# A change to a kernel

A Trainium2 kernel in raw Bass. Each change is traced through the code before it is run; then its result is given, and at the end why.

## The inputs

From the reference program:

~~~python
D_MODEL = 1024
BATCH = 1
SEQ = 1024
DEPTH = 2
N_MIXERS = 2
N_LAYERS_A = (DEPTH + 1) // 2
N_LAYERS_B = DEPTH // 2
CHUNK = 64
EPS = 1e-6
GDN_HEADS = 8
GDN_DK = 128
GDN_DV = 128
GDN_CONV = 4
GDN_QK = GDN_HEADS * GDN_DK
GDN_V = GDN_HEADS * GDN_DV
GDN_QKV = 2 * GDN_QK + GDN_V
GDN_IN = 2 * GDN_QK + 2 * GDN_V + 2 * GDN_HEADS
GLA_HEADS = 4
GLA_DK = D_MODEL // 2 // GLA_HEADS
GLA_DV = D_MODEL // GLA_HEADS
GLA_GATE_RANK = 16
GLA_TAU = 16.0
GLA_K = GLA_HEADS * GLA_DK
GLA_V = GLA_HEADS * GLA_DV
GLA_IN = 2 * GLA_K + 2 * GLA_V + GLA_GATE_RANK
D_FF = 2816
FFN_CONV = 3
kernel_name = "hybrid_gdn_gla_convglu_sandwich"
_drawn_inputs = setup_inputs
def setup_inputs(seed: int = 0) -> dict:
    key = jax.random.key(seed)
    ks = jax.random.split(key, 20)
    f32 = jnp.float32
    nrm = lambda k, shape, scale: jax.random.normal(k, shape, f32) * scale
    gain = lambda k, shape: 1.0 + 0.05 * jax.random.normal(k, shape, f32)
    dt = jnp.exp(jax.random.uniform(ks[4], (N_LAYERS_A, GDN_HEADS), f32,
                                    np.log(1e-3), np.log(1e-1)))
    return {
        "x": jax.random.normal(ks[0], (BATCH, SEQ, D_MODEL), f32),
        "gdn_w_in": nrm(ks[1], (N_LAYERS_A, D_MODEL, GDN_IN), D_MODEL ** -0.5),
        "gdn_conv_w": nrm(ks[2], (N_LAYERS_A, GDN_CONV, GDN_QKV), GDN_CONV ** -0.5),
        "gdn_a_log": jnp.log(jax.random.uniform(ks[3], (N_LAYERS_A, GDN_HEADS), f32, 1.0, 16.0)),
        "gdn_dt_bias": dt + jnp.log(-jnp.expm1(-dt)),
        "gdn_o_norm": gain(ks[5], (N_LAYERS_A, GDN_DV)),
        "gdn_w_out": nrm(ks[6], (N_LAYERS_A, GDN_V, D_MODEL), GDN_V ** -0.5),
        "gla_w_in": nrm(ks[7], (N_LAYERS_B, D_MODEL, GLA_IN), D_MODEL ** -0.5),
        "gla_w_gate_up": nrm(ks[8], (N_LAYERS_B, GLA_GATE_RANK, GLA_K), GLA_GATE_RANK ** -0.5),
        "gla_gate_bias": nrm(ks[9], (N_LAYERS_B, GLA_K), 0.1),
        "gla_o_norm": gain(ks[10], (N_LAYERS_B, GLA_DV)),
        "gla_w_out": nrm(ks[11], (N_LAYERS_B, GLA_V, D_MODEL), GLA_V ** -0.5),
        "mix_pre_norm": gain(ks[12], (DEPTH, D_MODEL)),
        "mix_post_norm": gain(ks[13], (DEPTH, D_MODEL)),
        "ffn_pre_norm": gain(ks[14], (DEPTH, D_MODEL)),
        "ffn_post_norm": gain(ks[15], (DEPTH, D_MODEL)),
        "ffn_w_up": nrm(ks[16], (DEPTH, D_MODEL, 2 * D_FF), D_MODEL ** -0.5),
        "ffn_conv_w": nrm(ks[17], (DEPTH, FFN_CONV, 2 * D_FF), FFN_CONV ** -0.5),
        "ffn_w_down": nrm(ks[18], (DEPTH, D_FF, D_MODEL), D_FF ** -0.5),
    }
def setup_inputs(seed=0):
    import zlib
    import numpy as np
    out = dict(_drawn_inputs(seed))
    spreads = {}
    factors = {}
    for name, (base, spread) in spreads.items():
        noise = np.random.default_rng([zlib.crc32(name.encode()), seed]).standard_normal(out[name].shape)
        drawn = base * np.exp(spread * noise) if base else spread * noise
        out[name] = __import__('jax').numpy.asarray(drawn.astype(out[name].dtype))
    for name, factor in factors.items():
        out[name] = (out[name] * factor).astype(out[name].dtype)
    return out
~~~

## The kernel

This version passes the check below. Parts that the changes do not touch are left out, as marked.

~~~python
import math
from contextlib import ExitStack
import concourse.bass as bass
from concourse import mybir
P = 128
T = 1024
D = 1024
KT = D // P
NT = T // P
HALF = 512
EPS = 1e-6
F32 = mybir.dt.float32
# ... lines 13 to 50 left out
class FirstWeight:
# ... lines 52 to 61 left out
    def high(self, act):
        act.wait_ge(self.s_raw, 16)
        act.activation(self.w_hi[:, :], self.raw[:, :], ACT.Copy).then_inc(self.s_hi, 1)
# ... lines 65 to 74 left out
def ffn(nc, ctx, layer, w_up, conv_w, w_down, x_hi, x_lo, acc, ahead):
# ... lines 76 to 93 left out
    s_silu = sem("gate_activated")
# ... lines 95 to 132 left out
    def gpsimd(pool):
        def split(g, c):
            pool.wait_ge(s_hi, 6 * g + c + 1)
            k = slot(c)
            pool.tensor_tensor(w_lo[k][:, :], raw[k][:, :], w_hi[k][:, :].bitcast(F32), ALU.subtract) \
                .then_inc(s_lo, 1)
# ... lines 139 to 142 left out
    def scalar(act):
        def high(g, c):
            act.wait_ge(s_raw[slot(c)], 16 * turn(g, c) + 16)
            if isinstance(g, int):
                if c >= RING:
                    act.wait_ge(s_up, c - RING + 1)
            elif c in (3, 4):
                act.wait_ge(s_bank, 2 * NT * g)
            else:
                act.wait_ge(s_up, 4 * g + (0, 1, 2, None, None, 3)[c])
            act.activation(w_hi[slot(c)][:, :], raw[slot(c)][:, :], ACT.Copy).then_inc(s_hi, 1)
        def silu(g, j):
            act.wait_ge(s_conv, 4 * g + 2 * j + 1)
            act.activation(gate[:, :], gate[:, :], ACT.Silu).then_inc(s_silu, 1)
# ... lines 157 to 181 left out
    def add_down(dve, g, start, stop):
        for b in range(start, stop):
            dve.wait_ge(s_bank, 2 * NT * g + b + 1)
            part = acc[:, b // 2, (b % 2) * HALF:(b % 2 + 1) * HALF]
            dve.tensor_tensor(part, down_ps[b % 4][:, :], part, ALU.add).then_inc(s_free, 1)
    def add_tile(dve, c, s):
        for half in range(2):
            dve.wait_ge(s_bank, 2 * NT * (GROUPS - 1) + 2 * c + half + 1)
            part = acc[:, bass.ds(c, 1), half * HALF:(half + 1) * HALF].rearrange("p a d -> p (a d)")
            dve.tensor_tensor(part, down_ps[2 * s + half][:, :], part, ALU.add).then_inc(s_free, 1)
    def vector(dve):
        def conv(g, k, out, down=None):
# ... lines 194 to 205 left out
            dve.scalar_tensor_tensor(out=out[:, 2:T], in0=src[:, 0:T - 2], scalar=w[:, 0, 0:1],
                                     in1=out[:, 2:T], op0=ALU.mult, op1=ALU.add).then_inc(s_conv, 1)
        def hidden(g, j, down=None):
# ... lines 209 to 212 left out
            dve.wait_ge(s_silu, 2 * g + j + 1)
# ... lines 214 to 275 left out
    return dict(sync=sync, gpsimd=gpsimd, scalar=scalar, vector=vector, tensor=tensor, down_tile=down_tile,
                add_tile=add_tile, added=s_free, added_before=4 + 2 * NT * (GROUPS - 1),
                turned=[p[:, :].rearrange("p (k t) -> p k t", k=KT) for p in up_ps], squares=gate)
def token_pass(nc, tag, consts, x_in, x_out, post_gain, pre_gain, x_hi, x_lo, acc=None, lead=None,
               mixed=None, w_out=None):
    ident, eps = consts["ident"], consts["eps"]
    ctx = ExitStack()
    with ctx:
# ... lines 284 to 292 left out
        turned = lead["turned"] if lead else [ps(f"{n_}turned{i}", [P, KT, P]) for i in range(2)]
# ... lines 294 to 304 left out
        if w_out is not None:
# ... lines 306 to 317 left out
            s_m = sem("m_product_done")
# ... lines 319 to 329 left out
        def steps(engine, step, unrolled=False):
# ... lines 331 to 391 left out
        def _(act):
            def mixed_high(i, s):
                act.wait_ge(s_oraw[s], 16 * i + 16)
                if not first(i):
                    act.wait_ge(s_m, i * 2 + s - 1)
                act.activation(o_hi[s][:, :, :], o_raw[s][:, :, :], ACT.Copy).then_inc(s_ohi, 1)
            def m_deviation(i, s):
                if w_out is not None:
                    act.wait_ge(s_m, i * 2 + s + 1)
# ... lines 401 to 406 left out
                act.activation(std[s][:, 0:1], ss[s][:, 0:1], ACT.Sqrt, scale=1.0 / D,
                               bias=eps[:, 0:1]).then_inc(s_mstd, 1)
            def x_deviation(i, s):
# ... lines 410 to 415 left out
                act.activation(std[1 - s][:, 1:2], ss[1 - s][:, 1:2], ACT.Sqrt, scale=1.0 / D,
                               bias=eps[:, 0:1]).then_inc(s_xstd, 1)
# ... lines 418 to 465 left out
        def _(dve):
            def step(i, s, lags):
                if lead and 0 in lags and not (isinstance(i, int) and 2 * i + s >= NT - 1):
                    lead["add_tile"](dve, i * 2 + s + 1, 1 - s)
                if post_gain is not None and 0 in lags:
# ... lines 471 to 479 left out
                    dve.tensor_tensor(xn[s][:, :], xn[s][:, :], xt[s][:, :], ALU.add).then_inc(s_xn, 1)
# ... lines 481 to 506 left out
        def _(pe):
            def weights_arrive():
                for kt in range(KT):
                    pe.wait_ge(s_wlo[kt % 2], kt // 2 + 1)
                    for s in range(2):
# ... lines 512 to 515 left out
                        if kt == KT - 1:
                            last.then_inc(s_m, 1)
# ... lines 518 to 521 left out
            def step(i, s, lags):
                if w_out is not None and 0 in lags and not first(i):
# ... lines 524 to 528 left out
                    last.then_inc(s_m, 1)
# ... lines 530 to 544 left out
def constants(nc, ctx):
# ... lines 546 to 549 left out
    eps = sb("eps", [P, 1])
# ... lines 551 to 577 left out
def first_pass(nc, consts, x_in, pre_gain, x_hi, x_lo):
    ident, eps = consts["ident"], consts["eps"]
    ctx = ExitStack()
    with ctx:
        sb, ps = buffers(nc, ctx)
        sem = semaphores(nc, ctx, "first_")
        RINGS = 4
# ... lines 585 to 589 left out
        turned = [ps(f"first_turned{i}", [P, KT, P]) for i in range(RINGS)]
# ... lines 591 to 608 left out
        def _(act):
            def deviation(c):
# ... lines 611 to 615 left out
                act.activation(std[:, c:c + 1], ss[:, c:c + 1], ACT.Sqrt, scale=1.0 / D,
                               bias=eps[:, 0:1]).then_inc(s_std, 1)
            def high(c):
                act.wait_ge(s_turn, c + 1)
                act.activation(x_hi[:, :, c * P:(c + 1) * P], turned[c % RINGS][:, :, :], ACT.Copy).then_inc(s_hi, 1)
            deviation(0)
            deviation(1)
            for c in range(NT):
                if c + 2 < NT:
                    deviation(c + 2)
                high(c)
        @block.vector
        def _(dve):
# ... lines 629 to 638 left out
            def low(c):
                at = slice(c * P, (c + 1) * P)
                dve.wait_ge(s_hi, c + 1)
                dve.tensor_tensor(x_lo[:, :, at], turned[c % RINGS][:, :, :], x_hi[:, :, at].bitcast(F32),
# ... lines 643 to 650 left out
        def _(pe):
            for c in range(NT):
# ... lines 653 to 655 left out
                for kt in range(KT):
                    last = pe.transpose(turned[c % RINGS][:, kt, :], xs[c % RINGS][:, kt * P:(kt + 1) * P],
# ... lines 658 to 680 left out
def mixer_tail(nc, sem, eps, ident, w_out, mixed, x_in, x_out, post_gain, pre_gain, x_hi, x_lo, x_raw, early, w_hi, w_lo, w_raw,
               acc, rows, scratch, part_ps, late_ps, turned, follows):
    E = len(acc)
# ... lines 684 to 692 left out
    s_m, s_add = sem("m_product_done"), sem("m_parts_added")
# ... lines 694 to 698 left out
    def tokens(t):
        return slice(t * P, (t + 1) * P)
    def halves(half):
# ... lines 702 to 708 stand in the diff
    class Sync:
        @staticmethod
        def weight(sp, kt):
# ... lines 712 to 735 left out
    class Scalar:
# ... lines 737 to 753 left out
        def passes(act):
            def m_deviation(t):
                act.wait_ge(*((s_add, 2 * t + 2) if t < E else (s_m, t + 1)))
# ... lines 757 to 759 left out
                act.activation(xn[t % 2], m_of(t), ACT.Square, accum_out=ss[:, t:t + 1])
                act.drain()
                act.activation(std[:, t:t + 1], ss[:, t:t + 1], ACT.Sqrt, scale=1.0 / D,
                               bias=eps[:, 0:1]).then_inc(s_mstd, 1)
            def x_deviation(t):
                act.wait_ge(s_xn, t + 1)
                act.activation(xs[t % 2], xn[t % 2], ACT.Square, accum_out=ss[:, NT + t:NT + t + 1])
                act.drain()
                act.activation(std[:, NT + t:NT + t + 1], ss[:, NT + t:NT + t + 1], ACT.Sqrt, scale=1.0 / D,
                               bias=eps[:, 0:1]).then_inc(s_xstd, 1)
            def x_high(t):
                act.wait_ge(s_turn, t + 1)
                act.activation(x_hi[:, :, tokens(t)], turned[t % 2], ACT.Copy).then_inc(s_xhi, 1)
            for t in range(NT + 2):
                if t <= E:
# ... lines 775 to 779 left out
                if E < t < NT:
                    m_deviation(t)
                if t == NT - 2:
                    follows.high(act)
# ... lines 784 to 794 left out
    class Vector:
        @staticmethod
        def last_low(dve, source, kt, half, count):
            dve.wait_ge(s_lhi, count)
            dve.tensor_tensor(x_lo[:, kt, halves(half)], source[:, halves(half)],
                              x_hi[:, kt, halves(half)].bitcast(F32), ALU.subtract).then_inc(s_llo, 1)
# ... lines 801 to 807 stand in the diff
            def m_normed(t):
                dve.wait_ge(s_mstd, t + 1)
                dve.reciprocal(rms[:, t:t + 1], std[:, t:t + 1])
# ... lines 811 to 815 left out
                dve.tensor_tensor(xn[t % 2], xn[t % 2], xt[t % 2], ALU.add).then_inc(s_xn, 1)
# ... lines 817 to 821 left out
                                         op0=ALU.mult, op1=ALU.mult).then_inc(s_xs, 1)
            def x_low(t):
                dve.wait_ge(s_xhi, t + 1)
# ... lines 825 to 835 stand in the diff
                    x_normed(t - 1)
                if t >= 2:
                    x_low(t - 2)
                if E < t < NT:
                    m_normed(t)
    class Tensor:
        units = early * 2 * (E + 1)
# ... lines 843 to 847 left out
        def parts(pe, some):
            for n in some:
# ... lines 850 to 856 left out
                last = Tensor.product(pe, part_ps, t, half, kt, kt == 0, t < E and kt == early - 1)
                if t < E and kt == early - 1:
                    last.then_inc(s_part, 1)
        @staticmethod
        def late(pe, t, half):
            for kt in range(early, KT):
                last = Tensor.product(pe, m_ps(t), t, half, kt, t < E and kt == early, kt == KT - 1)
            if half:
                last.then_inc(s_m, 1)
        @staticmethod
        def passes(pe):
            def turn(t):
                pe.wait_ge(s_xs, t + 1)
                if t >= 2:
                    pe.wait_ge(s_free, t - 1)
                for kt in range(KT):
# ... lines 873 to 889 stand in the diff
                    for kt in range(early):
                        Tensor.product(pe, m_ps(t), t, half, kt, kt == 0, False)
                        if kt == early // 2 and turned_tiles <= t - 2:
# ... lines 893 to 901 left out
def gdn(nc, consts, w_in, w_gates, conv_w, a_log, dt_bias, o_gain, x_hi, x_lo, x_raw, mixed, cum_rows, w_out, x_in, x_out,
        post_gain, pre_gain, follows):
    ident, upper, ones, eps = consts["ident"], consts["upper"], consts["ones"], consts["eps"]
    ctx = ExitStack()
    with ctx:
# ... lines 907 to 916 left out
        qT, kT, vT = (sb(f"g_{x}T", [P, T]) for x in "qkv")
# ... lines 918 to 924 left out
        from_start = chunks("fromstart")
# ... lines 926 to 935 left out
        wTn = chunks("wTn")
        qdT = chunks("qdT")
# ... lines 938 to 952 left out
        ssk, stdk, rsk, ssq, stdq, rq = (sb(f"g_{x}", [P, NT]) for x in ("ssk", "stdk", "rsk", "ssq", "stdq", "rq"))
# ... lines 954 to 968 left out
        pm = ps("g_pm", [P, T])
        pt = ps("g_pt", [P, 2 * T])
# ... lines 971 to 976 left out
        def by_chunk(x, at=0):
            return x[:, at:at + T].rearrange("p (c t) -> p c t", c=NT)
# ... lines 979 to 989 left out
        s_conv, s_silu = sem("conv_done"), sem("conv_activated")
# ... lines 991 to 996 left out
        s_kk, s_at = sem("key_products_done"), sem("coupling_matrix_made")
        s_near, s_back, s_first = sem("near_blocks_copied"), sem("near_inverse_turned"), sem("near_inverse_spread")
        s_qtok, s_qsq = sem("queries_by_token_in_psum"), sem("query_squares_made")
        s_qss, s_qstd = sem("query_squares_summed"), sem("query_norms_made")
# ... lines 1001 to 1005 left out
        s_qd = sem("queries_decayed")
# ... lines 1007 to 1021 left out
        tail = mixer_tail(nc, sem, eps, ident, w_out, mixed, x_in, x_out, post_gain, pre_gain, x_hi, x_lo, x_raw, L,
# ... lines 1023 to 1026 left out
        def peeled(h):
            return isinstance(h, int) and h == 0
        def final(h):
            return isinstance(h, int) and h == H - 1
# ... lines 1031 to 1044 left out
        def _(sp):
# ... lines 1046 to 1068 left out
            def body(h):
                for k in (1, 2) if final(h) else (1, 2, 3, 4):
                    sp.wait_ge(s_lo, begun(h, k - SLOTS))
                    load(h, k)
                    if k == 1 and not final(h):
# ... lines 1074 to 1076 left out
            def after(h):
                free = [((s_a, halves(L, 1, 1)),), ((s_dx, 2 * H),), ((s_conv, 3 * L + 2),),
                        ((s_t, 2 * J * L + 2), (s_qd, H)), ((s_conv, 3 * L + 3), (s_a, halves(L, 2, 1)))]
# ... lines 1080 to 1099 left out
        def _(pool):
# ... lines 1101 to 1106 left out
            def split(h, k):
                pool.wait_ge(s_hi, begun(h, k))
                s = slot(k)
                pool.tensor_tensor(w_lo[s][:, :], raw[s][:, :], w_hi[s][:, :].bitcast(F32), ALU.subtract) \
                    .then_inc(s_lo, 1)
# ... lines 1112 to 1116 left out
            def near_blocks(h):
                pool.drain()
                pool.wait_ge(s_at, h + 1)
# ... lines 1120 to 1131 left out
                                   ALU.mult).then_inc(s_first, 1)
            split(0, -1)
            split(0, 0)
# ... lines 1135 to 1144 stand in the diff
                coupling(h, 2)
                if not peeled(h):
                    pool.wait_ge(s_kdp, 8 * h)
# ... lines 1148 to 1150 left out
                if final(h):
                    PoolTail.weight(pool, 0)
                pool.tensor_tensor(kb[:, :, :], kt[:, :, :], wide(hg[:, G_CUM_EXP, :]), ALU.mult).then_inc(s_kb, 1)
                if not final(h):
                    split(h, 4)
# ... lines 1156 to 1168 left out
        def _(act):
            def high(h, k):
                s = slot(k)
                act.wait_ge(s_raw[s], 16 * (2 * h + (k + 1) // 2) + 16)
                if not (peeled(h) and k < 1):
                    act.wait_ge(s_a, halves(h, k - SLOTS, 1))
                act.activation(w_hi[s][:, :], raw[s][:, :], ACT.Copy).then_inc(s_hi, 1)
            def evict(h, k, half):
                cols = slice(half * HALF, (half + 1) * HALF)
                if k == 0 and not peeled(h):
                    act.wait_ge(s_g, h)
                act.wait_ge(s_a, halves(h, k, half))
                if k == 3 or (final(h) and k == 2):
                    if half == 0 and not peeled(h):
                        act.wait_ge(s_ost, 16 * h)
                    act.activation(zc[:, cols], pa[:, cols], ACT.Silu).then_inc(s_u, 1)
                    return
                out = u[1] if k in (0, 2) else u[0]
                ins = act.activation(out[:, pad + half * HALF:pad + (half + 1) * HALF], pa[:, cols], ACT.Copy)
                if k in (0, 1):
                    row = taps[:, bass.ds(3 * h + 2 * k, 1), :]
                    ins = act.activation((qT, vT)[k][:, cols], pa[:, cols], ACT.Copy, scale=row[:, 0, pad:pad + 1])
                ins.then_inc(s_u, 1)
            def silu(x, count):
                act.wait_ge(s_conv, count)
                act.activation(x[:, :], x[:, :], ACT.Silu).then_inc(s_silu, 1)
            def decay_exps(h):
# ... lines 1196 to 1198 left out
                if not peeled(h):
                    act.wait_ge(s_qd, h)
                act.activation(from_start[:, :, :], by_chunk(columns), ACT.Exp).then_inc(s_dx, 1)
            def key_squares(h):
# ... lines 1203 to 1205 left out
                act.activation(aT[:, :, :], by_chunk(pm), ACT.Square).then_inc(s_ksq, 1)
                if not peeled(h):
                    act.wait_ge(s_kb, h)
                act.activation(kt[:, :, :], by_chunk(pm), ACT.Copy).then_inc(s_kc, 1)
            def key_deviation(h):
                act.wait_ge(s_kss, h + 1)
                act.activation(stdk[:, :], ssk[:, :], ACT.Sqrt, bias=eps[:, 0:1]).then_inc(s_kstd, 1)
# ... lines 1213 to 1220 left out
                        7: lambda: ScalarTail.keep(act, 1, 0)}
            def scan(h, projects, scans):
                beside = {} if projects else tail_beside()
                if projects:
# ... lines 1225 to 1244 stand in the diff
                act.drain()
            def output_squares(h):
                act.activation(inv[:, :, :], on[:, :, :], ACT.Square).then_inc(s_sqo, 1)
            def output_deviation(h):
                act.wait_ge(s_sso, h + 1)
                act.activation(stdo[:, :], sso[:, :], ACT.Sqrt, scale=1.0 / P, bias=eps[:, 0:1]) \
                    .then_inc(s_stdo, 1)
            def output_norm(h):
                act.wait_ge(s_rso, h + 1)
                for c in range(NT):
                    ins = act.activation(on[:, c, :], on[:, c, :], ACT.Copy, scale=rso[:, c:c + 1])
                ins.then_inc(s_on, 1)
            def m1_copies(h, n):
                for a in range(2):
                    part = slice(4 * a, 4 * a + 4)
                    act.wait_ge(s_m1p, 2 * J * h + 2 * n + a + 1)
                    if n < J - 1:
                        out, psum = m1[:, part, :], by_chunk(pm)[:, part, :]
                    else:
                        out, psum = m1[:, part, 0:P // 2], by_chunk(pm)[:, part, 0:P // 2]
                    act.activation(out, psum, ACT.Copy).then_inc(s_m1, 1)
            def scale_values(h):
                act.wait_ge(s_vtok, h + 1)
                for c in range(NT):
                    ins = act.activation(vb[:, c, :], by_chunk(pm)[:, c, :], ACT.Copy, scale=stdk[:, c:c + 1])
                ins.then_inc(s_vb, 1)
# ... lines 1271 to 1284 stand in the diff
                if final(h):
                    ScalarTail.weight(act, 0)
                    ScalarTail.weight(act, 1)
                m1_copies(h, 2)
                evict(h, 2, 1)
                if not final(h):
                    high(h, 4)
# ... lines 1292 to 1295 left out
                if final(h):
                    ScalarTail.mixed_tile(act, 0)
                if not final(h):
                    evict(h, 3, 0)
                    silu(kT, 3 * h + 4)
                act.wait_ge(s_w, h + 1)
                act.activation(wTn[:, :, :], by_chunk(pm), ACT.Copy, scale=-1.0).then_inc(s_wn, 1)
                if not final(h):
# ... lines 1304 to 1310 stand in the diff
                act.wait_ge(s_gy, 1)
                act.activation(g_den[:, :, :], g_den[:, :, :], ACT.Exp)
                act.activation(g_abs[:, :, :], g_abs[:, :, :], ACT.Exp, scale=-1.0)
                act.drain()
                act.activation(g_abs[:, :, :], g_abs[:, :, :], ACT.Ln, bias=consts["ones"][:, 0:1]).then_inc(s_gx, 1)
# ... lines 1316 to 1322 left out
            high(0, -1)
            high(0, 0)
            gate_exps()
            evict(0, -1, 0)
            evict(0, -1, 1)
            silu(kT, 1)
# ... lines 1329 to 1334 left out
            def after(h):
                scan(h, False, True)
                output_copy(h - 1)
                output_squares(h - 1)
                ScalarTail.keep(act, 1, 1)
                output_deviation(h - 1)
                output_norm(h - 1)
# ... lines 1342 to 1355 left out
        def _(dve):
            def conv(x, source, tap_row, landed, some):
                w = taps[:, bass.ds(tap_row, 1), :]
                for n in some:
# ... lines 1360 to 1365 left out
                    else:
                        ins = dve.scalar_tensor_tensor(out=x[:, :], in0=source[:, tap:tap + T],
                                                       scalar=w[:, 0, tap:tap + 1], in1=x[:, :],
                                                       op0=ALU.mult, op1=ALU.add)
                        if n == pad:
                            ins.then_inc(s_conv, 1)
            def conv_q(h, some):
                conv(qT, u[1], 3 * h, halves(h, 0, 1), some)
            def conv_v(h, some):
                conv(vT, u[0], 3 * h + 2, halves(h, 1, 1), some)
            def conv_next_k(h, some):
                if not final(h):
                    conv(kT, u[1], 3 * h + 4, halves(h, 2, 1), some)
            def update_state(h, c):
# ... lines 1380 to 1384 left out
                else:
                    dve.scalar_tensor_tensor(out=state[:, :], in0=state[:, :], scalar=chunk_decay[:, c:c + 1],
                                             in1=added, op0=ALU.mult, op1=ALU.add).then_inc(s_state, 1)
# ... lines 1388 to 1407 left out
            def key_sums(h):
                dve.wait_ge(s_ksq, h + 1)
                dve.tensor_reduce(out=ssk[:, :], in_=aT[:, :, :], axis=AX_X, op=ALU.add).then_inc(s_kss, 1)
# ... lines 1411 to 1422 left out
            def coupling_matrix(h):
                dve.drain()
                dve.wait_ge(s_kk, h + 1)
                dve.tensor_tensor(aT[:, :, :], by_chunk(pm), decay[:, :, :], ALU.mult).then_inc(s_at, 1)
# ... lines 1427 to 1443 left out
            def near_rows(h, some):
                a, x = eights(lane_a), eights(lane_x)
                for r in some:
# ... lines 1447 to 1451 left out
                    dve.tensor_reduce(out=x[:, :, r, 0:r], in_=product, axis=AX_X, op=ALU.add, negate=True)
            def near_joined(h, second):
# ... lines 1454 to 1462 left out
                if not second:
                    dve.tensor_tensor(product, rows(a[:, n:B, 0:n]), columns(x[:, 0:n, 0:n]), ALU.mult)
                    dve.drain()
                    dve.tensor_reduce(out=y, in_=product, axis=AX_X, op=ALU.add)
                else:
                    dve.tensor_tensor(product, rows(x[:, n:B, n:B]), columns(y), ALU.mult)
                    dve.drain()
                    dve.tensor_reduce(out=x[:, n:B, 0:n], in_=product, axis=AX_X, op=ALU.add, negate=True)
# ... lines 1471 to 1482 left out
            def scan(h, projects, scans):
                beside = {}
                if projects:
# ... lines 1486 to 1501 left out
            def output_sums(h):
                dve.wait_ge(s_sqo, h + 1)
                dve.tensor_reduce(out=sso[:, :], in_=inv[:, :, :], axis=AX_X, op=ALU.add)
                dve.drain()
                dve.tensor_tensor(sso[:, :], sso[:, :], rq[:, :], ALU.mult)
                dve.drain()
                dve.tensor_tensor(sso[:, :], sso[:, :], rq[:, :], ALU.mult).then_inc(s_sso, 1)
            def output_norm(h):
                dve.wait_ge(s_stdo, h + 1)
                dve.reciprocal(rso[:, :], stdo[:, :])
                dve.drain()
                dve.tensor_tensor(rso[:, :], rso[:, :], rq[:, :], ALU.mult).then_inc(s_rso, 1)
            def output_gate(h):
                dve.wait_ge(s_oT, h + 1)
                dve.scalar_tensor_tensor(out=zc[:, :], in0=pm[:, :], scalar=gain[:, 0:1], in1=zc[:, :],
                                         op0=ALU.mult, op1=ALU.mult).then_inc(s_og, 1)
            def join(h, n):
                for a in range(2):
                    part = slice(a * 4, a * 4 + 4)
                    dve.drain()
                    dve.wait_ge(s_x, 2 * J * h + 2 * n + a + 1)
                    x = pt[:, a * T:(a + 1) * T].rearrange("p (m c t) -> p m c t", m=2, c=4)
                    if n == J - 1:
                        low, high = slice(0, P // 2), slice(P // 2, P)
                        dve.tensor_tensor(invT[low, part, high], invT[low, part, high], x[low, 1, :, high],
                                          ALU.subtract).then_inc(s_t, 1)
                        continue
                    was, wasT = (inv, invT) if n else (first, firstT)
# ... lines 1530 to 1543 stand in the diff
                conv_v(h, (2, 3))
                dve.wait_ge(s_qstd, h + 1)
                dve.reciprocal(rq[:, :], stdq[:, :])
                dve.drain()
                dve.tensor_scalar(rq[:, :], rq[:, :], float(P) ** -0.5, None, ALU.mult)
                dve.tensor_copy(chunk_decay[:, :], hg[:, G_CHUNK, :])
                join(h, 1)
                join(h, 2)
                dve.wait_ge(s_g, h + 1)
                dve.tensor_tensor(attn[:, :, :], by_chunk(pm), decay[:, :, :], ALU.mult).then_inc(s_ap, 1)
                conv_next_k(h, range(GDN_TAPS))
                if not final(h):
                    key_chain(h + 1)
            def lane_sets():
                dve.tensor_reduce(out=in_half[:, 0:1], in_=masks[:, 1, :], axis=AX_X, op=ALU.add)
                dve.tensor_reduce(out=in_quarter[:, :], in_=ident[:, :].rearrange("p (q x) -> p q x", q=4),
                                  axis=AX_X, op=ALU.add)
# ... lines 1561 to 1563 left out
                dve.tensor_scalar(in_half[:, 1:2], in_half[:, 0:1], -1.0, 1.0, ALU.mult, ALU.add)
            def make_gates():
# ... lines 1566 to 1574 left out
                dve.tensor_tensor(g_y[:, :, :], a_logits, dt[:, :].unsqueeze(2).to_broadcast([P, H, NT]), ALU.add)
# ... lines 1576 to 1579 left out
                dve.scalar_tensor_tensor(out=g_y[:, :, :], in0=g_y[:, :, :], scalar=0.0, in1=g_abs[:, :, :],
                                         op0=ALU.max, op1=ALU.add)
                dve.tensor_scalar(g_den[:, :, :], g_den[:, :, :], 1.0, None, ALU.add)
# ... lines 1583 to 1606 left out
            def after(h):
                scan(h, False, True)
                output_sums(h - 1)
                output_norm(h - 1)
                dve.wait_ge(s_oT, h)
                for half in range(2):
                    at = slice(half * HALF, (half + 1) * HALF)
                    dve.scalar_tensor_tensor(out=zc[:, at], in0=pm[:, at], scalar=gain[:, 0:1], in1=zc[:, at],
# ... lines 1615 to 1621 left out
        def _(pe):
            def fill(h, *some):
                for n in some:
                    if final(h) and n >= 24:
# ... lines 1626 to 1639 left out
            def scan_value(h, c):
# ... lines 1641 to 1648 left out
                pe.matmul(out, wTn[:, c, :], state[:, :], start=False, stop=True).then_inc(s_vnp, 1)
            def scan_output(h, c):
                out = pt[:, c * P:(c + 1) * P]
                if c:
                    pe.matmul(out, qdT[:, c, :], state[:, :], start=True, stop=False)
# ... lines 1654 to 1661 left out
            def turn(source):
                for c in range(NT):
                    last = pe.transpose(by_chunk(pm)[:, c, :], source[:, c, :], ident[:, :])
                return last
            def keys_by_token(h):
                pe.wait_ge(s_silu, 3 * h + 1)
                if not peeled(h):
                    pe.wait_ge(s_wn, h)
                turn(by_chunk(kT)).then_inc(s_ktok, 1)
            def key_products(h):
                pe.wait_ge(s_kc, h + 1)
                for c in range(NT):
                    at = slice(c * P, (c + 1) * P)
                    last = pe.matmul(pm[:, at], kT[:, at], kT[:, at], start=True, stop=True)
# ... lines 1676 to 1682 stand in the diff
                turn(on).then_inc(s_oT, 1)
            def query_key_products(h):
                for c in range(NT):
                    at = slice(c * P, (c + 1) * P)
                    last = pe.matmul(pm[:, at], kT[:, at], qT[:, at], start=True, stop=True)
                last.then_inc(s_g, 1)
            def values_by_token(h):
                pe.wait_ge(s_silu, 3 * h + 3)
                pe.wait_ge(s_ap, h + 1)
                turn(by_chunk(vT)).then_inc(s_vtok, 1)
            low, high = slice(0, P // 2), slice(P // 2, P)
            def coupled(h, n):
                pe.wait_ge(s_ct, J * h + n + 1)
                x = inv if n else first
                for a in range(2):
                    if n:
                        pe.wait_ge(s_t, 2 * J * h + 2 * n - 1 + a)
                    for c in range(4 * a, 4 * a + 4):
                        out = by_chunk(pm)[:, c, :]
# ... lines 1702 to 1706 left out
            def joined(h, n):
                xT = invT if n else firstT
                for a in range(2):
                    pe.wait_ge(s_m1, 2 * J * h + 2 * n + a + 1)
                    for c in range(4):
                        at = a * T + c * P
                        i = 4 * a + c
                        if n == J - 1:
                            last = pe.matmul(pt[:, at + HALF + P // 2:at + HALF + P], m1[:, i, :],
                                             xT[:, i, high], start=True, stop=True)
# ... lines 1717 to 1721 left out
            def w_product(h):
# ... lines 1723 to 1725 left out
                for c in range(NT):
                    last = pe.matmul(pm[:, c * P:(c + 1) * P], kb[:, c, :], invT[:, c, :], start=True, stop=True)
                last.then_inc(s_w, 1)
            def prepare(h):
                def some(*fills):
                    if not peeled(h):
                        fill(h, *fills)
# ... lines 1733 to 1750 stand in the diff
                some(21, 22)
                coupled(h, 2)
                some(23)
# ... lines 1754 to 1761 left out
                if not final(h):
# ... lines 1763 to 1783 left out
            def first_scan():
# ... lines 1785 to 1790 left out
                decay_rows()
                fill(0, *range(0, 6))
                keys_by_token(0)
# ... lines 1794 to 1807 stand in the diff
                    first_scan()
                else:
                    scan(h)
# ... lines 1811 to 1833 left out
def gla(nc, consts, w_in, w_small, w_up, bias, o_gain, x_hi, x_lo, x_raw, mixed, w_out, x_in, x_out, post_gain,
        pre_gain, follows):
    ident, eps, masks = consts["ident"], consts["eps"], consts["masks"]
# ... lines 1837 to 1841 left out
    with ctx:
# ... lines 1843 to 1857 left out
        qT, kT, bh, attn, tmp, qd, kd = (sb("l_" + x, [P, T]) for x in ("qT", "kT", "bh", "attn", "tmp", "qd", "kd"))
# ... lines 1859 to 1868 left out
        pm = ps("l_pm", [P, T])
        pt = ps("l_pt", [P, 2 * T])
        lowT_ps = pm[0:GLA_RANK, :]
        scratch = [sb(f"l_{x}", [P, 2 * NT]) for x in ("ss", "std", "rms")]
        def by_chunk(x):
            return x[:, :].rearrange("p (c t) -> p c t", c=NT)
# ... lines 1875 to 1904 left out
        tail = mixer_tail(nc, sem, eps, ident, w_out, mixed, x_in, x_out, post_gain, pre_gain, x_hi, x_lo, x_raw, early,
# ... lines 1906 to 1908 left out
        def peeled(h):
            return isinstance(h, int) and h == 0
        def final(h):
            return isinstance(h, int) and h == L
# ... lines 1913 to 1920 left out
        def _(sp):
# ... lines 1922 to 1933 left out
            sp.dma_start(b[:, :], bias).then_inc(s_in, 16)
# ... lines 1935 to 1965 left out
        def _(pool):
            def split(h, k):
                pool.wait_ge(s_hi, GLA_TILES * h + k + 1)
                s = k % SLOTS
                pool.tensor_tensor(w_lo[s][:, :], raw[s][:, :], w_hi[s][:, :].bitcast(F32), ALU.subtract) \
                    .then_inc(s_lo, 1)
# ... lines 1972 to 1990 left out
        def _(act):
            def high(h, k):
                act.wait_ge(s_raw[k % SLOTS], 16 * (3 * h + k // 2) + 16)
                if not (peeled(h) and k < SLOTS):
                    act.wait_ge(s_a, HALVES * h + 2 * (k - SLOTS) + 2)
                act.activation(w_hi[k % SLOTS][:, :], raw[k % SLOTS][:, :], ACT.Copy).then_inc(s_hi, 1)
            def evict(h, n):
                act.wait_ge(s_a, HALVES * h + n + 1)
                cols = slice(n % 2 * HALF, (n % 2 + 1) * HALF)
                out = (qT, kT, *vT, *r)[n // 2]
                act.activation(out[:, cols], pa[:, cols], ACT.Copy,
                               scale=float(GLA_DK) ** -0.5 if n < 2 else 1.0).then_inc(s_u, 1)
                if n % 2 and not (final(h) and n // 2 + SLOTS >= GLA_TILES):
                    high(h, n // 2 + SLOTS)
# ... lines 2005 to 2016 left out
            def output_squares(h):
                act.wait_ge(s_o, 8 * h + 8)
                act.activation(on[:, :, :], pt[:, :].rearrange("p (c d) -> p c d", c=NT), ACT.Square) \
                    .then_inc(s_sqo, 1)
# ... lines 2021 to 2036 left out
            def prepare(h):
# ... lines 2038 to 2054 left out
                act.activation(kt[:, :, :], by_chunk(pm), ACT.Copy).then_inc(s_kt, 1)
# ... lines 2056 to 2095 left out
        def _(dve):
            def update_state(h, c):
# ... lines 2098 to 2104 left out
                dve.scalar_tensor_tensor(out=out[:, :], in0=state[c % 2][:, :], scalar=cd[:, c:c + 1], in1=psum,
                                         op0=ALU.mult, op1=ALU.add).then_inc(s_state, 1)
            def gate_biased(h, half):
# ... lines 2108 to 2110 left out
                dve.tensor_scalar(y[:, cols], pa[:, cols], b[:, bass.ds(h, 1)], None, ALU.add).then_inc(s_y, 1)
# ... lines 2112 to 2152 left out
            def output_sums(h):
                dve.wait_ge(s_sqo, h + 1)
                dve.tensor_reduce(out=sso[:, :], in_=on[:, :, :], axis=AX_X, op=ALU.add).then_inc(s_sso, 1)
            def output_norm(h):
                dve.wait_ge(s_stdo, h + 1)
                dve.reciprocal(rso[:, :], stdo[:, :])
                dve.drain()
                dve.tensor_tensor(on[:, :, :], pt[:, :].rearrange("p (c d) -> p c d", c=NT),
                                  wide(rso[:, :], GLA_DV), ALU.mult).then_inc(s_on, 1)
# ... lines 2162 to 2246 left out
        def _(pe):
# ... lines 2248 to 2266 left out
            def scan_chunk(h, c):
# ... lines 2268 to 2280 left out
                pe.matmul(out, by_chunk(attn)[:, c, :], v[:, c, :], start=c == 0, stop=True).then_inc(s_o, 1)
# ... lines 2282 to 2330 left out
            def prepare(h):
# ... lines 2332 to 2346 left out
                turn(by_chunk(pm), by_chunk(kd)).then_inc(s_ktp, 1)
# ... lines 2348 to 2362 left out
def build_program(nc, x, gdn_w_in, gdn_w_gates, gdn_conv_w, gdn_a_log, gdn_dt_bias, gdn_o_gain, gdn_w_out,
# ... lines 2364 to 2368 left out
    with ExitStack() as ctx:
# ... lines 2370 to 2379 left out
        def feed_forward(stack, layer, ahead, x_in, x_out, pre_gain):
            with nc.sbuf_tensor(f"acc{layer}", [P, NT, D], F32) as acc:
# ... lines 2382 to 2451 left out
~~~

## The check

Each version is built for the chip and then run in the instruction-level simulator with its race detector on. The run must end, and the outputs must be finite and agree with the reference within bounds. A version can fail by a data race, a semaphore race, a deadlock, NaN or inf, wrong values, a read of memory that it has not written, or a refusal by the build. The simulator fills memory that was never written with NaN and refuses most reads of bytes that still belong to an earlier tile. The race detector takes semaphore waits and drains, with what follows from them, as order. Queue order serves between TensorE's matmuls and transposes, except in the row-tile case below; on another engine it does not order a compute instruction's write after an earlier compute instruction's read, whatever the distance. It also counts as data races, when nothing orders them, two engines on one PSUM bank and 32-partition quadrant, reads included; two matmuls from different row tiles of one tiling mode into one bank and quadrant; and two Pool instructions in which different Q7 cores both read or both write the same 16 partitions, the cores being counted from each operand's start partition. A wait on an engine's compute instruction covers its earlier compute instructions. Most reads of SBUF or PSUM bytes last written under another tensor's name are refused, padding included.

## Change 1, to the kernel above

~~~diff
--- before.py
+++ after.py
@@ -702,7 +702,7 @@
         return slice(half * HALF, (half + 1) * HALF)
     def m_ps(t):
         if t < E:
-            return (late_ps, *(x.rearrange("p k t -> p (k t)") for x in turned[::-1]))[t % 3]
+            return (late_ps, *(x.rearrange("p k t -> p (k t)") for x in turned[::-1]))[t if t < 3 else 1]
         return part_ps if (t - E) % 2 == 0 else late_ps
     def m_of(t):
         return acc[t] if t < E else m_ps(t)[:, :]
@@ -801,7 +801,7 @@
         @staticmethod
         def passes(dve):
             def add(t):
-                dve.wait_ge(s_m, t + 1)
+                dve.wait_ge(s_m, t + 1 if t < 3 else t + 2)
                 for half in range(2):
                     dve.tensor_tensor(acc[t][:, halves(half)], m_ps(t)[:, halves(half)], acc[t][:, halves(half)],
                                       ALU.add).then_inc(s_add, 1)
@@ -825,11 +825,10 @@
                 dve.tensor_tensor(x_lo[:, :, tokens(t)], turned[t % 2], x_hi[:, :, tokens(t)].bitcast(F32),
                                   ALU.subtract).then_inc(s_free, 1)
             dve.wait_ge(s_kept, 2 * E)
-            add(0)
+            for t in range(E):
+                add(t)
             dve.wait_ge(s_gain, 32)
             for t in range(NT + 2):
-                if t + 1 < E:
-                    add(t + 1)
                 if t <= E:
                     m_normed(t)
                 if 0 <= t - 1 < NT:
@@ -873,17 +872,17 @@
                     last = pe.transpose(turned[t % 2][:, kt, :], xs[t % 2][:, kt * P:(kt + 1) * P], ident[:, :])
                 last.then_inc(s_turn, 1)
             pe.wait_ge(s_wlo, KT)
-            for t in range(E + 1):
+            for t in (*range(min(E, 3)), E, *range(3, E)):
                 pe.wait_ge(s_llo, (KT - early) * (1 if t < NT // 2 else 2))
                 if 3 <= t < E:
-                    pe.wait_ge(s_add, 2 * (t - 2))
+                    pe.wait_ge(s_add, 2 * (t - 1))
                 for half in range(2):
                     Tensor.late(pe, t, half)
             turned_tiles = 0
             for t in range(E + 1, NT):
                 pe.wait_ge(s_olo, t + 1)
                 if t == E + 1:
-                    pe.wait_ge(s_add, 2 * E)
+                    pe.wait_ge(s_add, 2)
                 else:
                     pe.wait_ge(s_post, t - 1)
                 for half in range(2):
@@ -1135,10 +1134,13 @@
             def body(h):
                 split(h, 1)
                 near_blocks(h)
+                if peeled(h):
+                    split(h, 2)
                 spread(h, 0)
                 spread(h, 1)
                 coupling(h, 0)
-                split(h, 2)
+                if not peeled(h):
+                    split(h, 2)
                 if not final(h):
                     split(h, 3)
                 coupling(h, 1)
@@ -1225,20 +1227,15 @@
                     beside = {0: lambda: high(h, 1),
                               1: lambda: evict(h, 0, 0),
                               3: lambda: (evict(h, 0, 1), high(h, 2)),
-                              5: lambda: evict(h, 1, 0),
-                              6: lambda: silu(qT, 3 * h + 2)}
+                              5: lambda: evict(h, 1, 0)}
                 for n in range(NT):
                     if scans:
                         act.wait_ge(s_vnp, 8 * (h - 1) + n + 1)
                         act.activation(vn[n % 2][:, :], pt[:, T:T + P], ACT.Copy).then_inc(s_vn, 1)
+                    if n == 0 and projects and not peeled(h):
+                        evict(h - 1, 3, 1)
                     if n in beside:
                         beside[n]()
-                if projects:
-                    act.wait_ge(s_qtok, h + 1)
-                    act.activation(wTn[:, :, :], by_chunk(pm), ACT.Square).then_inc(s_qsq, 1)
-                    evict(h, 1, 1)
-                    if not final(h):
-                        high(h, 3)
             def output_copy(h):
                 act.wait_ge(s_kdp, 8 * h + 8)
                 act.activation(on[:, :, :], by_chunk(pt), ACT.Copy).then_inc(s_oc, 1)
@@ -1271,14 +1268,19 @@
             def prepare(h):
                 if not peeled(h):
                     output_copy(h - 1)
+                    output_squares(h - 1)
+                silu(qT, 3 * h + 2)
+                evict(h, 1, 1)
                 m1_copies(h, 0)
-                if not peeled(h):
-                    output_squares(h - 1)
-                act.wait_ge(s_qss, h + 1)
-                act.activation(stdq[:, :], ssq[:, :], ACT.Sqrt, bias=eps[:, 0:1]).then_inc(s_qstd, 1)
                 if not peeled(h):
                     output_deviation(h - 1)
                     output_norm(h - 1)
+                act.wait_ge(s_qtok, h + 1)
+                act.activation(wTn[:, :, :], by_chunk(pm), ACT.Square).then_inc(s_qsq, 1)
+                if not final(h):
+                    high(h, 3)
+                act.wait_ge(s_qss, h + 1)
+                act.activation(stdq[:, :], ssq[:, :], ACT.Sqrt, bias=eps[:, 0:1]).then_inc(s_qstd, 1)
                 evict(h, 2, 0)
                 m1_copies(h, 1)
                 silu(vT, 3 * h + 3)
@@ -1304,7 +1306,6 @@
                     key_squares(h + 1)
                     decay_exps(h + 1)
                     key_deviation(h + 1)
-                    evict(h, 3, 1)
             def gate_exps():
                 act.wait_ge(s_rates, 32)
                 act.activation(rate[:, :], rate[:, :], ACT.Exp)
@@ -1530,14 +1531,14 @@
                     dve.tensor_tensor(inv[:, part, :], was[:, part, :], x[:, 0], ALU.subtract)
                     dve.tensor_tensor(invT[:, part, :], wasT[:, part, :], x[:, 1], ALU.subtract).then_inc(s_t, 1)
             def prepare(h):
+                if not peeled(h):
+                    output_sums(h - 1)
+                    output_norm(h - 1)
+                join(h, 0)
+                dve.wait_ge(s_silu, 3 * h + 2)
+                dve.tensor_tensor(qdT[:, :, :], by_chunk(qT), from_start[:, :, :], ALU.mult).then_inc(s_qd, 1)
                 dve.wait_ge(s_qsq, h + 1)
                 dve.tensor_reduce(out=ssq[:, :], in_=wTn[:, :, :], axis=AX_X, op=ALU.add).then_inc(s_qss, 1)
-                if not peeled(h):
-                    output_sums(h - 1)
-                dve.tensor_tensor(qdT[:, :, :], by_chunk(qT), from_start[:, :, :], ALU.mult).then_inc(s_qd, 1)
-                join(h, 0)
-                if not peeled(h):
-                    output_norm(h - 1)
                 conv_v(h, (1,))
                 if not peeled(h):
                     output_gate(h - 1)
@@ -1676,7 +1677,6 @@
                 last.then_inc(s_kk, 1)
             def queries_by_token(h):
                 pe.wait_ge(s_silu, 3 * h + 2)
-                pe.wait_ge(s_at, h + 1)
                 turn(by_chunk(qT)).then_inc(s_qtok, 1)
             def output_turn(h):
                 pe.wait_ge(s_on, h + 1)
@@ -1733,18 +1733,22 @@
                 if peeled(h):
                     fill(h, *range(16, 24))
                 pe.wait_ge(s_first, 2 * h + 2)
-                pe.wait_ge(s_qsq, h + 1)
+                pe.wait_ge(s_at, h + 1)
                 coupled(h, 0)
                 some(16)
                 if not peeled(h):
                     pe.wait_ge(s_oc, h)
                 joined(h, 0)
+                queries_by_token(h)
                 some(17, 18)
                 if not peeled(h):
+                    pe.wait_ge(s_qsq, h + 1)
                     output_turn(h - 1)
                 some(19)
                 if not peeled(h):
                     pe.wait_ge(s_og, h)
+                else:
+                    pe.wait_ge(s_qsq, h + 1)
                 coupled(h, 1)
                 some(20)
                 joined(h, 1)
@@ -1794,14 +1798,11 @@
                 fill(0, 6, 7)
                 key_products(0)
                 fill(0, *range(8, 16))
-                queries_by_token(0)
             def scan(h):
                 for c in range(NT):
                     scan_value(h - 1, c)
                     fill(h, 2 * c)
                     scan_output(h - 1, c)
-                    if c == NT - 1:
-                        queries_by_token(h)
                     fill(h, 2 * c + 1)
             def body(h):
                 if peeled(h):
~~~

### Trace

1. Hunks, in order.
- `m_ps`: tiles t >= 3 below E move from the rotation `t % 3` to index 1, `turned[1]`.
- `add`: waits `s_m` at t + 2 for t >= 3.
- Vector `passes`: every add now precedes the gain wait and `m_normed`.
- Tensor `passes`: order 0, 1, 2, E, 3, ...; the `s_add` thresholds change.
- Pool `body`: in head 0, `split(h, 2)` comes right after `near_blocks`.
- Scalar `scan`: `evict(h - 1, 3, 1)` joins at n = 0; `silu(qT)`, the query squares, `evict(h, 1, 1)` and `high(h, 3)` leave.
- Scalar `prepare`: these return in a new order, and the old tail `evict(h, 3, 1)` goes.
- Vector `prepare`: the output sums and norm come first, then join 0, `qdT`, and `ssq`.
- Tensor: `queries_by_token` moves behind `joined(h, 0)`; the `s_at` and `s_qsq` waits move.

2. Tail counts, supposing E = 4. TensorE runs 0, 1, 2, 4, 3, so `s_m` is 1, 2, 3, 4, 5. `add(3)` waits for 5, which is tile 3. `m_deviation(4)` waits for 5, which covers tile 4. With E = 2 the order is 0, 1, 2 and the counts are unchanged. With E = 3 the order is 0, 1, 2, 3, and `add(2)` waits for 3. All agree.

3. Is the PSUM of tile 3 free? It takes `turned[1]`, last used by tile 1. The wait `s_add >= 2 * (t - 1)` is 4, so adds 0 and 1 are complete. For t = 4 < E it would be 6, adds 0 to 2 only, while `add(3)` still reads `turned[1]`. That is a race if E >= 5. `E = len(acc)` is printed, but both call sites' lists are left out. The visible `keep(act, 1, 0)` and `keep(act, 1, 1)` suggest two kept tiles in `gdn`; `gla` stays open.

4. Tile E + 1 writes `late_ps`, whose earlier reader is `add(0)`. The wait `s_add >= 2` covers it. Tile E uses `part_ps`, as before. `turn(0)` writes `turned[0]` after `s_xs >= 1`. That increment follows all the adds on VectorE, so the wait covers them. Can the adds block? No late tile that the adds wait for needs anything from `m_normed`, so there is no cycle.

5. Moved `evict(h - 1, 3, 1)`. The eviction order on `s_u` remains (3,0), (3,1), (0,0). At n = 0 ScalarE first waits on `s_vnp` 8(h-1)+1, produced by `scan_value(h - 1, 0)` ahead of the next fills. The refill of that half of `pa` is n = 4, at c = 2, so no cycle forms. `zc` is read by `output_gate(h - 1)`, which follows `s_oT`, `s_on` and so the eviction.

6. `output_squares(h - 1)` now runs before `m1_copies(h, 0)`. It reads `on`, and the `act.drain()` that ends `output_copy` separates the write. It writes `inv`. `coupled(h - 1, 2)` read that on TensorE before the last `s_kdp` of the head, which `output_copy` waited for. VectorE runs `output_sums`, then `join(h, 0)`, whose `dve.drain()` orders the read before the new `inv`. Whether the near-row scratch shares `inv` is in left-out lines.

7. `qdT` now follows only `s_silu >= 3 * h + 2`. ScalarE made `from_start` earlier than that silu, so the wait covers it. The old `qdT` was read in `scan_output(h - 1)`; the silu comes after `output_copy`, which waited for the finished scan, so the overwrite is ordered. `decay_exps(h + 1)` still waits for `s_qd`.

8. Who owns `pm`? Key products are read by `coupling_matrix`; `coupled(h, 0)` now waits `s_at >= h + 1`. `joined(h, 0)` waits for both `s_m1` copies, so `queries_by_token` may overwrite. `output_turn` waits for `s_qsq` and `s_on`. In head 0, `coupled(h, 1)` waits for `s_qsq`; in later heads it waits for `s_og`, and `output_turn` waited for the squares. No reader is left exposed.

9. Does the new order close a cycle? In head 0 TensorE wants fills 16 to 23 before `s_first`. Fill 16 needs `evict(0, 1, 0)` (n = 5) and the moved split. Fill 20 needs `evict(0, 1, 1)`, which follows `silu(qT)` and no TensorE work of `prepare`. In later heads, Pool's `split(h, 3)` waits for `high(h, 3)`, behind `s_qtok`. That needs `joined(h, 0)`, hence `coupling(h, 0)`, which Pool issues earlier. VectorE's `output_sums` needs ScalarE's squares, and ScalarE's `output_deviation` needs those sums: both come forward in turn. `ssq` and `stdq` follow in matching order, then `evict(h, 2, 0)` with fills 16 to 19 issued before `coupled(h, 1)`.

10. `high(h, 3)` still waits for `s_a` of tile 1, so its weight slot is free. `evict(h, 2, 0)` overwrites `u[1]` after `silu(qT)` waited for conv_q. `wTn` takes query squares after the scan has read it, and its later overwrite comes after `s_qss`.

11. Pool in head 0: `near_blocks` opens with `pool.drain()`, and now `split(h, 2)` follows it, with its own wait on `s_hi`, which does not depend on the near blocks. The split uses all partitions, each core on its own 16. Were the near copies to start at partition 32 or later, other cores would touch the same partitions. The Trainium skill (GPSIMD Engine Reference) says consecutive Pool instructions are no barrier between cores. The operands of `near_blocks` are left out, so this is possible and not shown. Otherwise the split is independent: its `w_lo` slot is new to tile 2 and the `s_lo` order remains 1, 2, 3.

12. Weighing: the printed handoffs close. The doubts are a core conflict after `near_blocks` and an E of five or more, both races and both resting on unseen lines. The riskiest new access is the tile-3 write to `turned[1]`, closed by `pe.wait_ge(s_add, 2 * (t - 1))` when E is at most 4. The forecast is a pass, with a data race as the alternative.

Verdict before the run: it passes the check (chance of passing: 62 in 100).

### Result

The version passed the check. It also gave the right result on a Trainium2 chip.

## Why change 1 passed

A near version failed with a data race:

~~~text
PsumBankConflict: PSUM bank conflict (core 0): DVE READ(g_pt) and the earlier PE WRITE(g_pt) both use PSUM bank 6, partitions 0-31, and nothing orders them: the earlier instruction is PE instruction #3152 and engine DVE is only synchronized with PE instructions through #3149.
Prior Instruction I-3783 :  PE Matmult out=[dt.float32@g_pt_set+1024:[[2048, 128], [1, 512]]] in=[dt.float32r@g_outhi7_369_set:[[1024, 128], [1, 512]], dt.float32r@x_lo_set+7552:[[8192, 128], [1, 128]]] start_tensor_calc=False stop_tensor_calc=True tile_size=(128, 128) tile_position=(0, 0) 
[cut]
~~~

From that version to this one:

~~~diff
--- before.py
+++ after.py
@@ -802,5 +802,5 @@
         def passes(dve):
             def add(t):
-                dve.wait_ge(s_m, t + 1)
+                dve.wait_ge(s_m, t + 1 if t < 3 else t + 2)
                 for half in range(2):
                     dve.tensor_tensor(acc[t][:, halves(half)], m_ps(t)[:, halves(half)], acc[t][:, halves(half)],
~~~

The riskiest place is the tail's late products. TensorE now issues tile E before tile 3, so the count of `s_m` at the end of a tile is no longer always the tile number plus one. With E = 4 the order is 0, 1, 2, 4, 3, and tile 3 is the fifth increment. `dve.wait_ge(s_m, t + 1 if t < 3 else t + 2)` makes `add(3)` wait for 5.

The near version waited for 4, which tile 4 meets, while tile 3 was still being written. Its message fits. The TensorE write reads `x_lo_set+7552`, which is 7 * 1024 + 384: `kt` 7, tokens of tile 3, into `g_pt+1024`. VectorE was ordered only through #3149, short of #3152. The VectorE instruction is not printed; it is very likely the first half of `add(3)`.

The other side of the same bank is held by `pe.wait_ge(s_add, 2 * (t - 1))`. Tile 3 reuses `turned[1]` after adds 0 and 1.

The deciding rule comes from the code and the message: a wait on a count that one engine's compute instructions raise covers their increments in issue order, so it must name the position of the producer or a later one. The skill's PSUM page says that a TensorE write against a VectorE read in one bank and quadrant is a real collision on the chip.

The trace in hindsight. Step 2 decided it: under a supposed E = 4 it counted 5 for `add(3)`, which is exactly the near version's missing count.

Step 3 is false in "suggest two kept tiles in `gdn`". The changed wait matters only for t >= 3, and the failure lies in `g_pt`, so E is at least 4 there. The pass makes 5 or more unlikely, since `add(3)` and tile 4 would then meet in `turned[1]`.

Step 11 is false in "its `w_lo` slot is new to tile 2". `high(0, 2)` waits on `s_a` of tile k - SLOTS, so the slot is reused.

The core conflict doubted in step 11 was not reported in this version. Steps 3, 6 and 11 rested on left-out lines, as did the fill numbering in steps 5 and 9.

To carry over. When a change reorders the producers behind one counting semaphore, recount the position of each producer in issue order and check every wait against it, for each possible value of a hidden loop bound such as E.
